# A change to a kernel

A Trainium2 kernel in raw Bass. Each change is traced through the code before it is run; then its result is given, and at the end why.

## The inputs

From the reference program:

~~~python
D_MODEL = 1024
BATCH = 1
SEQ = 512
DEPTH = 2
CHUNK = 64
SUB = 8
EPS = 1e-6
D_FF = 4 * D_MODEL
HALF_MIX = D_MODEL // 2
HG_DK = 128
HG_HEADS = HALF_MIX // 128
HG_DV = HALF_MIX // HG_HEADS
HG_KD = HG_HEADS * HG_DK
HG_VD = HG_HEADS * HG_DV
GLA_HEADS = HALF_MIX // 128
GLA_DV = HALF_MIX // GLA_HEADS
GLA_DK = GLA_DV // 2
GLA_KD = GLA_HEADS * GLA_DK
GLA_VD = GLA_HEADS * GLA_DV
GLA_GATE_RANK = 16
GLA_GATE_TEMP = 16.0
EVEN_SPLITS = (HG_KD, HG_KD, HG_VD, HG_VD, GLA_KD, GLA_KD, GLA_VD, GLA_VD, GLA_GATE_RANK)
EVEN_IN = 2 * HG_KD + 2 * HG_VD + 2 * GLA_KD + 2 * GLA_VD + GLA_GATE_RANK
EVEN_MIX = HG_VD + GLA_VD
MLA_HEADS = D_MODEL // 128
MLA_Q_RANK = 3 * D_MODEL // 8
MLA_KV_RANK = D_MODEL // 4
MLA_NOPE = 128
MLA_ROPE = 64
MLA_V = 128
ODD_SPLITS = (MLA_Q_RANK, MLA_KV_RANK, MLA_ROPE)
ODD_IN = MLA_Q_RANK + MLA_KV_RANK + MLA_ROPE
ROPE_THETA = 10000.0
Q_BLOCK = 128
MAX_POS_OFFSET = 8192
N_EVEN = (DEPTH + 1) // 2
N_ODD = DEPTH // 2
def setup_inputs(seed: int = 0) -> dict:
    key = jax.random.key(seed)
    ks = jax.random.split(key, 18)
    f32 = jnp.float32
    def dense(k, shape):
        return jax.random.normal(k, shape, f32) * shape[-2] ** -0.5
    def gain(k, shape):
        return 1.0 + 0.02 * jax.random.normal(k, shape, f32)
    x = jax.random.normal(ks[0], (BATCH, SEQ, D_MODEL), f32)
    offset = jax.random.randint(ks[1], (BATCH, 1), 0, MAX_POS_OFFSET, dtype=jnp.int32)
    positions = offset + jnp.arange(SEQ, dtype=jnp.int32)[None, :]
    return {
        'x': x,
        'positions': positions,
        'norm_gains': gain(ks[2], (DEPTH, 4, D_MODEL)),
        'ev_w_in': dense(ks[3], (N_EVEN, D_MODEL, EVEN_IN)),
        'hg_lb_table': 0.5 * jax.random.normal(ks[4], (N_EVEN + 1, HG_KD), f32),
        'gla_w_gate': dense(ks[5], (N_EVEN, GLA_GATE_RANK, GLA_KD)),
        'gla_b_gate': 0.1 * jax.random.normal(ks[6], (N_EVEN, GLA_KD), f32),
        'hg_out_norm': gain(ks[7], (N_EVEN, HG_DV)),
        'gla_out_norm': gain(ks[8], (N_EVEN, GLA_DV)),
        'ev_w_out': dense(ks[9], (N_EVEN, EVEN_MIX, D_MODEL)),
        'od_w_in': dense(ks[10], (N_ODD, D_MODEL, ODD_IN)),
        'mla_q_norm': gain(ks[11], (N_ODD, MLA_Q_RANK)),
        'mla_w_uq': dense(ks[12], (N_ODD, MLA_Q_RANK, MLA_HEADS * (MLA_NOPE + MLA_ROPE))),
        'mla_kv_norm': gain(ks[13], (N_ODD, MLA_KV_RANK)),
        'mla_w_ukv': dense(ks[14], (N_ODD, MLA_KV_RANK, MLA_HEADS * (MLA_NOPE + MLA_V))),
        'od_w_out': dense(ks[15], (N_ODD, MLA_HEADS * MLA_V, D_MODEL)),
        'mlp_w1': dense(ks[16], (DEPTH, D_MODEL, D_FF)),
        'mlp_w2': dense(ks[17], (DEPTH, D_FF, D_MODEL)),
    }
def setup_inputs(seed=0):
    import zlib
    import numpy as np
    out = dict(_drawn_inputs(seed))
    spreads = {}
    factors = {'hg_out_norm': 5.228, 'gla_out_norm': 5.345, 'mla_q_norm': 8.0, 'mla_kv_norm': 4.675}
    for name, (base, spread) in spreads.items():
        noise = np.random.default_rng([zlib.crc32(name.encode()), seed]).standard_normal(out[name].shape)
        drawn = base * np.exp(spread * noise) if base else spread * noise
        out[name] = __import__('jax').numpy.asarray(drawn.astype(out[name].dtype))
    for name, factor in factors.items():
        out[name] = (out[name] * factor).astype(out[name].dtype)
    return out
~~~

## The kernel

This version passes the check below. Parts that the changes do not touch are left out, as marked.

~~~python
from contextlib import ExitStack
import concourse.bass as bass
from concourse import mybir
ALU = mybir.AluOpType
ACT = mybir.ActivationFunctionType
F32 = mybir.dt.float32
F32R = mybir.dt.float32r
I32 = mybir.dt.int32
AX_X = mybir.AxisListType.X
P = 128
T = 512
D = 1024
KD = D // P
NT = T // P
F = 4 * D
GROUPS = F // D
EPS = 1e-6
EXP_MAX = -87.0
HEADS = 4
GLA_DK = 64
GATE_RANK = 16
GATE_TEMP = 16.0
LEVELS = 7
PAIRS = 7
Q_RANK_T, KV_RANK_T = 3, 2
MLA_HEADS = 8
NOPE, ROPE, VDIM = 128, 64, 128
SCALE = float(NOPE + ROPE) ** -0.5
MASKED = -1e30
HQ, HF, HI, HG, GQ, GK, GV, GR, GA = 0, 512, 1024, 1536, 2048, 2304, 2560, 3072, 3584
V_LB, V_BG, V_HGN, V_GLN, V_QN, V_KVN, V_ROWS = 64, 72, 74, 75, 76, 79, 81
STAGE, SPLIT = 2, 4
UNIT = KD * P
TWO_PI_A, TWO_PI_B, TWO_PI_C = 6.28125, 0.0019350051879882812, 3.0199159819567e-07
MAGIC = 12582912.0
PI_IN = 3.1415925
def trunk(nc, x, positions, norm_gains, ev_w_in, hg_lb_table, gla_w_gate, gla_b_gate, hg_out_norm,
          gla_out_norm, ev_w_out, od_w_in, mla_q_norm, mla_w_uq, mla_kv_norm, mla_w_ukv, od_w_out,
          mlp_w1, mlp_w2, rope_const, out):
    PACKS = [("gla", 0), ("gla", 1), ("hg", 0), ("hg", 1), ("hg", 2), ("hg", 3)]
    HEAD = [4, 5, 6, 7, 0, 1, 2, 3]
    PACK_OF = [0, 0, 1, 1, 2, 3, 4, 5]
    FIRST = [0, 2, 4, 5, 6, 7]
    def gate_col(o):
        return GR + (HEAD[o] - 4) * P if HEAD[o] >= 4 else HG + HEAD[o] * P
    def key_tiles(p):
        kind, a = PACKS[p]
        if kind == "gla":
            return [(("k", p), GK + a * P), (("q", p), GQ + a * P), (("z", p), None)]
        return [(("f", p), HF + a * P), (("q", p), HQ + a * P)]
    def value_tiles(p):
        kind, a = PACKS[p]
        return [(("v", o), (GV + (HEAD[o] - 4) * P) if kind == "gla" else HI + a * P)
                for o in range(8) if PACK_OF[o] == p]
    GATES = [(), (), (0, 1), (2, 3), (4,), (5,), (6, 7), ()]
    SLOTS = []
    for st in range(8):
        values = value_tiles(st - 1) if 1 <= st < 7 else []
        turned = [(("w", o), None) for (_, o), _ in values]
        keys = key_tiles(st) if st < 6 else []
        gates = [(("g", o), gate_col(o)) for o in GATES[st]]
        todo = values + (keys or gates)[:1] + turned + (keys + gates)[1:]
        items = [(st - 1, lv) for lv in range(LEVELS + 2)] if 1 <= st < 7 else []
        groups = [(o, c) for o in range(8) if PACK_OF[o] == st - 2 for c in range(NT)] if st >= 2 else []
        todo = todo or [(None, None)] * NT
        long_ = [i for i, (tile, col) in enumerate(todo) if col is not None or tile is None]
        n = len(long_)
        for i, (tile, col) in enumerate(todo):
            a, b = (long_.index(i), long_.index(i) + 1) if i in long_ else (0, 0)
            SLOTS.append((tile, col, items[a * len(items) // n:b * len(items) // n],
                          groups[a * len(groups) // n:b * len(groups) // n],
                          st if i == len(todo) - 1 and st < 6 else None))
    SLOTS += [(None, None, [], [], None)] * 4
    OUTPUTS, SQUARES, SUMS, MIXES = [[[] for _ in SLOTS] for _ in range(4)]
    pending = []
    for i, (tile, col, _, groups, _) in enumerate(SLOTS):
        if col is not None or tile is None:
            OUTPUTS[i] = pending
            pending = groups
            for o, c in OUTPUTS[i]:
                if c == NT - 1:
                    SQUARES[i].append(o)
    square_slot = [i for i in range(len(SLOTS)) for _ in SQUARES[i]] + [len(SLOTS) - 2]
    for o in range(8):
        gap = min(square_slot[o + 1] - square_slot[o], 3)
        MIXES[square_slot[o] + gap].append(o)
        SUMS[square_slot[o] + gap - 1].append(o)
    def rows(w, c0, c1):
        return w[:, c0:c1].rearrange("(k p) c -> p k c", p=P)
    units = []
    tile_of_unit = []
    tile_no = {}
    unit_no = {}
    def add_tile(name, unit=None):
        tile_no[name] = len(tile_no)
        if unit is not None:
            tile_of_unit[unit] = tile_no[name]
    def add_unit(name, loads):
        unit_no[name] = len(units)
        units.append(loads)
        tile_of_unit.append(None)
        return unit_no[name]
# ... lines 103 to 106 left out
    for tile, col, *_ in SLOTS:
        if tile is not None:
            add_tile(tile, None if col is None else add_unit(tile, [((KD, P), 0, P, rows(w, col, col + P))]))
    for m in range(KD):
        add_tile(("eo", m), add_unit(("eo", m), [((KD, P), 0, P, rows(ev_w_out[0], m * P, (m + 1) * P))]))
        add_tile(("x2", m))
    def add_mlp(layer):
        for g in range(GROUPS):
            for m in range(2 * KD):
                add_tile(("mlp", layer, g, m), add_unit(("mlp", layer, g, m), None))
# ... lines 117 to 156 left out
    def unit_size(u):
        return UNIT if units[u] is None else units[u][0][0][0] * units[u][0][0][1]
    with ExitStack() as ctx:
        def sb(name, shape, dt=F32, scope=ctx):
            return scope.enter_context(nc.sbuf_tensor(name, shape, dt))
        def sem(name):
            return ctx.enter_context(nc.semaphore(name))
# ... lines 164 to 206 left out
        GATE_SLOTS = 6
# ... lines 208 to 221 left out
        bank = [ctx.enter_context(nc.psum_tensor(f"bank{b}", [P, T], F32)) for b in range(2)]
        pp = [ctx.enter_context(nc.psum_tensor(f"pp{b}", [P, 8, P], F32)) for b in range(2)]
        po = ctx.enter_context(nc.psum_tensor("po", [P, T], F32))
        misc = ctx.enter_context(nc.psum_tensor("misc", [P, T], F32))
# ... lines 226 to 264 left out
        def says(name, s, value):
            read[tile_no[name]] = (s, value)
# ... lines 267 to 281 left out
        says(("ga", 0), ga_ready, 1)
        for (what, i) in [t for t, *_ in SLOTS if t is not None]:
            says((what, i), *{"f": (f_clamped, i - 1), "g": (gate_ready, i + 1), "q": (q_ready, i + 1),
                              "k": (k_ready, i + 1), "z": (z_read, i + 1), "v": (v_raw, i + 1), "w": (v_ready, i + 1)}[what])
        for k in range(KD):
            says(("x2", k), x2_ready, k + 1)
        def wait_read(eng, n):
            eng.wait_ge(*read[n])
        def wait_bank(eng, n, i=None):
            if i is None:
                if n >= 2:
                    wait_read(eng, n - 2)
            else:
                s, value = read[n - 2]
                eng.wait_ge(s, value + KD * (i - 1))
        def wait_tile(eng, n, i=0):
            eng.wait_ge(tile_done, n + 1 + 16 * i)
        def split_high(act, u, i=0):
            if u >= n_units:
                return
            act.wait_ge(stage_in[u % STAGE], loaded[u] + 16 * (16 // STAGE) * i)
            if u >= SPLIT:
                act.wait_ge(tile_done, tile_of_unit[u - SPLIT] + 1 + 16 * i)
            n = unit_size(u)
            nc.scalar.copy(w_hi[:, u % SPLIT, 0:n], stage[:, u % STAGE, 0:n]).then_inc(hi_ready, 1)
        def split_low(dve, u, i=0):
            if u >= n_units:
                return
            dve.wait_ge(hi_ready, u + 1 + 16 * i)
            n = unit_size(u)
            nc.vector.tensor_tensor(w_lo[:, u % SPLIT, 0:n], stage[:, u % STAGE, 0:n],
                                    w_hi[:, u % SPLIT, 0:n].bitcast(F32), ALU.subtract).then_inc(lo_ready, 1)
        AHEAD_HI, AHEAD_LO = SPLIT, SPLIT - 1
        class Chain:
            def __init__(self, eng, s):
                self.eng, self.sem, self.n = eng, s, 0
            def link(self, ins, i=0, per=0):
                self.n += 1
                ins.then_inc(self.sem, 1)
                self.eng.wait_ge(self.sem, self.n + per * i)
        def halves(ap, L):
            return ap.rearrange("p (b h j) -> p b h j", h=2, j=L)
        def gain(layer, n, k):
            c = (layer * 4 + n) * KD + k
            return vec[:, c:c + 1]
# ... lines 327 to 332 left out
            def stage_free(u, i=0):
                if u >= STAGE:
                    sp.wait_ge(hi_ready, u - STAGE + 1 + 16 * i)
                    sp.wait_ge(lo_ready, u - STAGE + 1 + 16 * i)
            def load(u):
                stage_free(u)
                for shape, c0, c1, src in units[u]:
                    size = shape[0] * shape[1]
                    slot = stage[:, u % STAGE, 0:size].rearrange("p (k c) -> p k c", k=shape[0])
                    if c0 is None:
                        dst = slot[:, c1, :].rearrange("p (h c) -> p h c", c=P)
                    else:
                        dst = slot[:, :, c0:c1]
                    sp.dma_start(dst, src).then_inc(stage_in[u % STAGE], 16)
# ... lines 347 to 373 left out
        def _(pool):
# ... lines 375 to 382 left out
            for lv in range(2, LEVELS):
                L = 64 >> lv
# ... lines 385 to 392 left out
            for p in range(len(PACKS)):
                pool.wait_ge(b_ready, p + 1)
                for lv in range(LEVELS + 1):
# ... lines 396 to 398 left out
                    L = 64 >> lv
                    if lv < LEVELS:
                        ref = halves(b_sb[:, :], L)[:, :, 0, L - 1:L]
                    else:
                        L = P // 2
                        ref = halves(b_sb[:, :], L)[:, :, 1, L - 1:L]
                    shape = [P, T // (2 * L), 2 * L]
                    nc.gpsimd.tensor_tensor(dec[:, item % 3, :].rearrange("p (b j) -> p b j", j=2 * L),
                                            b_sb[:, :].rearrange("p (b j) -> p b j", j=2 * L),
                                            ref.to_broadcast(shape), ALU.subtract).then_inc(d_ready, 1)
            pool.wait_ge(mix_ready, 8)
            pool.dma_start(x_tok[:, :, :], x[0].rearrange("(t p) d -> p t d", p=P)).then_inc(x_again, 16)
            pool.wait_ge(y_zero[0], 1)
            ch.link(nc.gpsimd.memset(mask_q[:, :], 0.0))
            ch.link(nc.gpsimd.memset(mask_k[:, :], 0.0))
            nc.gpsimd.memset(mask_q[0:1, 0:P // 2], MASKED).then_inc(consts_ready, 1)
            nc.gpsimd.memset(mask_k[0:1, P // 2:P], 1.0).then_inc(consts_ready, 1)
        @block.scalar
        def _(act):
            ch = Chain(act, act_chain)
            small = [(0, norm_gains.rearrange("l n (k p) -> (l n k) p", p=P)),
                     (V_LB, hg_lb_table.rearrange("r (h p) -> (r h) p", p=P)),
                     (V_BG, gla_b_gate.rearrange("e (k p) -> (e k) p", p=P)),
                     (V_HGN, hg_out_norm), (V_GLN, gla_out_norm),
                     (V_QN, mla_q_norm.rearrange("e (k p) -> (e k) p", p=P)),
                     (V_KVN, mla_kv_norm.rearrange("e (k p) -> (e k) p", p=P))]
            for r, src in small:
                act.dma_start(vrows[r:r + src.shape[0], :], src).then_inc(vec_in, 16)
            act.dma_start(w_gate[:, :], gla_w_gate[0]).then_inc(vec_in, 16)
            act.dma_start(ropec[:, :], rope_const).then_inc(vec_in, 16)
            def inv_rms(src, width, slot, ready):
                ch.link(nc.scalar.activation(rinv[:, slot, :], src, ACT.Ln, bias=eps[:, 0:1], scale=1.0 / width))
                nc.scalar.activation(rinv[:, slot, :], rinv[:, slot, :], ACT.Exp, scale=-0.5).then_inc(ready, 1)
            def pre_norm(j, xs, hs):
                for k in range(KD):
                    act.wait_ge(x_ready, xs + k + 1)
                    if k >= 2:
                        act.wait_ge(sq_used[j], k - 1)
                    nc.scalar.activation(sq[:, k % 2, :], xT[:, k, :], ACT.Square).then_inc(sq_ready[j], 1)
                act.wait_ge(sq_used[j], KD)
                inv_rms(misc[:, :], D, 0, r_ready[j])
                for k in range(KD):
                    act.wait_ge(h_f32, hs + k + 1)
                    nc.scalar.copy(h_hi[:, k, :], tmp[:, k % 2, :]).then_inc(h_high, 1)
            def y_square(j, ys, m):
                act.wait_ge(y_ready[j], ys + m + 1)
                if m >= 2:
                    act.wait_ge(sq_used[j], m - 1)
                nc.scalar.activation(sq[:, m % 2, :], y[:, m, :], ACT.Square).then_inc(sq_ready[j], 1)
            def post_norm(j):
                act.wait_ge(sq_used[j], KD)
                inv_rms(misc[:, :], D, 1, r_ready[j])
            def pump(u, i=0):
                split_high(act, u + AHEAD_HI, i)
            nc.scalar.preload_act_table_set("natural_log_exp_and_others")
            act.wait_ge(consts_ready, 4)
            act.wait_ge(vec_ready, 2)
            nc.scalar.activation(lbt[:, 1:3, :], lbt[:, 1:3, :], ACT.Exp).then_inc(vec_ready, 1)
            for u in range(AHEAD_HI):
                split_high(act, u)
            pre_norm(0, 0, 0)
            n = tile_no[("ga", 0)]
            wait_tile(act, n)
            nc.scalar.copy(ga_t[:, :], bank[n % 2][0:GATE_RANK, :]).then_inc(ga_ready, 1)
            pump(unit_no[("ga", 0)])
            def decay(p, lv):
                s = 1.0 if PACKS[p][0] == "hg" else 1.0 / GATE_TEMP
                item = p * (LEVELS + 2) + lv
                d = dec[:, item % 3, :]
                if lv <= LEVELS:
                    act.wait_ge(d_ready, p * (LEVELS + 1) + lv + 1)
                if lv < LEVELS:
                    v = halves(d, 64 >> lv)
                    nc.scalar.activation(v[:, :, 0, :], v[:, :, 0, :], ACT.Exp, scale=-s).then_inc(e_ready, 1)
                    nc.scalar.activation(v[:, :, 1, :], v[:, :, 1, :], ACT.Exp, scale=s).then_inc(e_ready, 1)
                elif lv == LEVELS:
                    nc.scalar.activation(d, d, ACT.Exp, scale=-s).then_inc(e_ready, 1)
                    if p >= 2:
                        act.wait_ge(state_ready, p - 1)
                    last = b_sb[:, :].rearrange("p (c j) -> p c j", j=P)[:, :, P - 1]
                    nc.scalar.activation(e_last[:, p % 2, :], last, ACT.Exp, scale=s).then_inc(e_ready, 1)
                else:
                    act.wait_ge(xl_ready, item - 2)
                    nc.scalar.activation(d, b_sb[:, :], ACT.Exp, scale=s).then_inc(e_ready, 1)
            def sigmoid(t, clamped, ready):
                act.wait_ge(*clamped)
                ch.link(nc.scalar.activation(t, t, ACT.Exp, scale=-1.0))
                ch.link(nc.scalar.activation(t, t, ACT.Ln, bias=1.0))
                nc.scalar.activation(t, t, ACT.Exp, scale=-1.0).then_inc(ready, 1)
            def evacuate(what, i):
                n = tile_no[(what, i)]
                ps = bank[n % 2][:, :]
                wait_tile(act, n)
                if what in ("q", "k") and i >= 3:
                    act.wait_ge(p_done, NT * FIRST[i - 2])
                if what == "f":
# ... lines 495 to 520 left out
            def head_square(o):
                act.wait_ge(o_done, o + 1)
                if o >= 1:
                    act.wait_ge(o_sum, o)
                    act.wait_ge(mix_ready, o)
                nc.scalar.activation(sq[:, 0, :], po[:, :], ACT.Square).then_inc(o_sq, 1)
                nc.scalar.activation(sq[:, 1, :], po[:, :], ACT.Copy).then_inc(o_read, 1)
            def head_norm(o):
                act.wait_ge(o_sum, o + 1)
                if o >= 1:
                    act.wait_ge(mix_f32, o)
                inv_rms(misc[:, :], P, 0, o_rinv)
            def head_high(o):
                act.wait_ge(mix_f32, o + 1)
                nc.scalar.copy(a_hi[:, HEAD[o], :], sq[:, 1, :]).then_inc(mix_high, 1)
            for i, (tile, col, items, groups, end) in enumerate(SLOTS):
                if tile is not None:
                    evacuate(*tile)
                    if col is not None:
                        pump(unit_no[tile])
                for p, lv in items:
# ... lines 542 to 548 left out
                for o, c in groups:
                    p = PACK_OF[o]
                    if c == 0 and FIRST[p] == o:
                        act.wait_ge(ket_done, p + 1)
                        nc.scalar.activation(ke_t[:, :, :].rearrange("p c d -> p (c d)"), misc[:, 0:(NT - 1) * P],
                                             ACT.Copy).then_inc(ket_ready, 1)
            def linear_out(name, j):
                for m in range(KD):
                    if m >= 1:
                        y_square(j, 0, m - 1)
                    wait_tile(act, tile_no[(name, m)])
                    pump(unit_no[(name, m)])
                y_square(j, 0, KD - 1)
                post_norm(j)
            linear_out("eo", 1)
            pre_norm(2, KD, KD)
            def mlp(layer, j):
                n0, u0 = tile_no[("mlp", layer, 0, 0)], unit_no[("mlp", layer, 0, 0)]
                def group(i, last):
                    for m in range(2 * KD):
                        n = n0 + m
                        wait_tile(act, n, i)
                        if m < KD:
                            if m >= 2:
                                act.wait_ge(hid_f32[layer], m - 1 + KD * i)
                            nc.scalar.activation(sq[:, m % 2, :], bank[n % 2][:, :], ACT.Relu).then_inc(relu_ready[layer], 1)
                        if not last or m < 2 * KD - AHEAD_HI or layer == 0:
                            pump(u0 + m, i)
                        if m < KD:
                            act.wait_ge(hid_f32[layer], m + 1 + KD * i)
                            nc.scalar.copy(a_hi[:, m, :], tmp[:, m % 2, :]).then_inc(hid_high[layer], 1)
                        elif last and m > KD:
                            y_square(j, (GROUPS - 1) * KD, m - KD - 1)
                with act.Fori(0, GROUPS - 1) as i:
                    group(i, False)
                group(GROUPS - 1, True)
                y_square(j, (GROUPS - 1) * KD, KD - 1)
                post_norm(j)
            mlp(0, 3)
            pre_norm(4, 2 * KD, 2 * KD)
            for m in range(5):
                n = tile_no[("oi", m)]
# ... lines 591 to 619 left out
            def q_evacuate(a):
                if a == 1:
                    act.wait_ge(rope_ready, 1)
                for hh in range(2):
                    n = tile_no[("qn", a, hh)]
                    wait_tile(act, n)
                    nc.scalar.activation(qn[:, a % 2, hh, :], bank[n % 2][:, :], ACT.Copy,
                                         scale=SCALE).then_inc(qn_ready, 1)
                pump(unit_no[("qn", a)])
                wait_tile(act, tile_no[("qr", a, 1)])
                pump(unit_no[("qr", a)])
            def att_out(h):
                act.wait_ge(pv_done, h + 1)
                nc.scalar.copy(a_hi[:, h, :], po[:, :]).then_inc(att_high, 1)
            q_evacuate(0)
            for j in range(4 * MLA_HEADS + 2):
                if j % 8 == 0 and j // 8 + 1 < MLA_HEADS // 2:
                    q_evacuate(j // 8 + 1)
                if j < 4 * MLA_HEADS:
                    width = (j % 4 + 1) * P
                    act.wait_ge(nmax_ready, j + 1)
                    nc.scalar.activation(prob[:, j % 3, 0:width], s_bank[j % 3][:, 0:width], ACT.Exp,
                                         bias=stat[:, 0, j:j + 1], accum_out=stat[:, 1, j:j + 1]).then_inc(prob_exp, 1)
                if j >= 6 and j % 4 == 2:
                    att_out(j // 4 - 1)
            att_out(MLA_HEADS - 1)
            linear_out("oo", 5)
            pre_norm(6, 3 * KD, 3 * KD + 5)
            mlp(1, 7)
        @block.vector
        def _(dve):
            ch = Chain(dve, dve_chain)
            def pump(u, i=0):
                split_low(dve, u + AHEAD_LO, i)
            def pre_norm(j, layer, which, hs):
                dve.wait_ge(r_ready[j], 1)
                for k in range(KD + 1):
                    if 2 <= k < KD:
                        dve.wait_ge(h_ready, hs + k - 1)
                    if k < KD:
                        nc.vector.scalar_tensor_tensor(out=tmp[:, k % 2, :], in0=xT[:, k, :], scalar=gain(layer, which, k),
                                                       in1=rinv[:, 0, :], op0=ALU.mult, op1=ALU.mult).then_inc(h_f32, 1)
                    if k >= 1:
                        dve.wait_ge(h_high, hs + k)
                        nc.vector.tensor_tensor(h_lo[:, k - 1, :], tmp[:, (k - 1) % 2, :],
                                                h_hi[:, k - 1, :].bitcast(F32), ALU.subtract).then_inc(h_ready, 1)
                dve.wait_ge(h_ready, hs + KD)
            def post_norm(j, layer, which):
                dve.wait_ge(r_ready[j], 1)
                for k in range(KD):
                    ch.link(nc.vector.scalar_tensor_tensor(out=y[:, k, :], in0=y[:, k, :], scalar=gain(layer, which, k),
                                                           in1=rinv[:, 1, :], op0=ALU.mult, op1=ALU.mult))
                    nc.vector.tensor_tensor(xT[:, k, :], xT[:, k, :], y[:, k, :], ALU.add).then_inc(x_ready, 1)
            dve.wait_ge(vec_done, 1)
            nc.vector.tensor_copy(vec[:, :], misc[:, 0:V_ROWS]).then_inc(vec_ready, 1)
            dve.wait_ge(vec_ready, 1)
            t0, t1 = vec[:, V_LB:V_LB + HEADS], vec[:, V_LB + HEADS:V_LB + 2 * HEADS]
            ch.link(nc.vector.tensor_tensor(lbt[:, 0, :], t0, t1, ALU.max))
            ch.link(nc.vector.tensor_tensor(lbt[:, 1, :], t0, lbt[:, 0, :], ALU.subtract))
            nc.vector.tensor_tensor(lbt[:, 2, :], t1, lbt[:, 0, :], ALU.subtract).then_inc(vec_ready, 1)
            dve.wait_ge(vec_ready, 3)
            ch.link(nc.vector.tensor_tensor(lbt[:, 0, :], lbt[:, 1, :], lbt[:, 2, :], ALU.add))
            ch.link(nc.vector.reciprocal(lbt[:, 3, :], lbt[:, 0, :]))
            ch.link(nc.vector.tensor_tensor(lbt[:, 4, :], lbt[:, 1, :], lbt[:, 3, :], ALU.mult))
            ch.link(nc.vector.tensor_scalar(lbt[:, 5, :], lbt[:, 4, :], -1.0, 1.0, ALU.mult, ALU.add))
            for b in range(2):
                nc.vector.memset(pp[b][:, 0, :], 0.0).then_inc(p_zero, 1)
            for k in range(KD):
                n = tile_no[("x", k)]
                wait_tile(dve, n)
                nc.vector.tensor_copy(xT[:, k, :], bank[n % 2][:, :]).then_inc(x_ready, 1)
            for u in range(AHEAD_LO):
                split_low(dve, u)
            pre_norm(0, 0, 0, 0)
            wait_tile(dve, tile_no[("ga", 0)])
            pump(unit_no[("ga", 0)])
            def decayed(p, lv):
                item = p * (LEVELS + 2) + lv
                q, k, e, x_ = qs[p % 3], ks[p % 3], dec[:, item % 3, :], xls[p % 2]
                done = p * (2 * LEVELS + 3) + 2 * lv
                dve.wait_ge(e_ready, done + 2 if lv <= LEVELS else done + 1)
                if lv < LEVELS:
                    L = 64 >> lv
                    nc.vector.tensor_tensor(halves(x_[:, lv, :], L)[:, :, 0, :], halves(k, L)[:, :, 0, :],
                                            halves(e, L)[:, :, 0, :], ALU.mult)
                    nc.vector.tensor_tensor(halves(x_[:, lv, :], L)[:, :, 1, :], halves(q, L)[:, :, 1, :],
                                            halves(e, L)[:, :, 1, :], ALU.mult).then_inc(xl_ready, 1)
                elif lv == LEVELS:
                    if p >= 1:
                        dve.wait_ge(ket_done, p)
                    nc.vector.tensor_tensor(ke[:, :], k, e, ALU.mult).then_inc(xl_ready, 1)
                else:
                    if p >= 2:
                        dve.wait_ge(o_done, FIRST[p - 1])
                    nc.vector.tensor_tensor(qes[p % 2], q, e, ALU.mult).then_inc(xl_ready, 1)
            def clamp(what, i):
                n = tile_no[(what, i)]
                wait_tile(dve, n)
                if what == "f":
                    dve.wait_ge(b_ready, i)
                    nc.vector.tensor_scalar(t_f[:, :], bank[n % 2][:, :], EXP_MAX, None, ALU.max).then_inc(f_clamped, 1)
                else:
                    dve.wait_ge(f_gate, 2)
                    if i >= 1:
                        dve.wait_ge(gate_ready, i)
                    nc.vector.tensor_scalar(t_g[:, :], bank[n % 2][:, :], EXP_MAX, None, ALU.max).then_inc(g_clamped, 1)
# ... lines 726 to 745 left out
            def cumulate(p):
                dve.wait_ge(f_log, p + 1)
                dve.wait_ge(f_gate, p + 1)
                for c in range(NT):
                    s = slice(c * P, (c + 1) * P)
                    ins = nc.vector.tensor_tensor_scan(b_sb[:, s], ones[:, :], t_f[:, s], 0.0, ALU.mult, ALU.add)
                ins.then_inc(b_ready, 1)
            def head_gate(o):
                dve.wait_ge(o_rinv, o + 1)
                g = V_HGN if HEAD[o] < 4 else V_GLN
                ch.link(nc.vector.scalar_tensor_tensor(out=sq[:, 1, :], in0=sq[:, 1, :], scalar=vec[:, g:g + 1],
                                                       in1=rinv[:, 0, :], op0=ALU.mult, op1=ALU.mult))
                dve.wait_ge(gate_ready, o + 1)
                nc.vector.tensor_tensor(sq[:, 1, :], sq[:, 1, :], y[:, o % GATE_SLOTS, :], ALU.mult).then_inc(mix_f32, 1)
            def head_low(o):
                dve.wait_ge(mix_high, o + 1)
                nc.vector.tensor_tensor(a_lo[:, HEAD[o], :], sq[:, 1, :], a_hi[:, HEAD[o], :].bitcast(F32),
                                        ALU.subtract).then_inc(mix_ready, 1)
            def update_state(p):
                dve.wait_ge(kv_done, p + 1)
                kv = misc[:, 0:(NT - 1) * P].rearrange("p (c d) -> p c d", c=NT - 1)
                ch.link(nc.vector.tensor_copy(state[:, 0, :], kv[:, 0, :]))
                for cc in range(1, NT - 1):
                    ins = nc.vector.scalar_tensor_tensor(
                        out=state[:, cc, :], in0=state[:, cc - 1, :], scalar=e_last[:, p % 2, cc:cc + 1],
                        in1=kv[:, cc, :], op0=ALU.mult, op1=ALU.add)
                    if cc < NT - 2:
                        ch.link(ins)
                ins.then_inc(state_ready, 1)
            def group(o, c):
# ... lines 776 to 783 left out
                nc.vector.tensor_reduce(a_sb[:, idx % 4, :], pm.rearrange("p (l t) -> p t l", l=PAIRS),
                                        AX_X, ALU.add).then_inc(a_ready, 1)
                if c == 1 and FIRST[PACK_OF[o]] == o:
                    update_state(PACK_OF[o])
            for i, (tile, col, items, groups, end) in enumerate(SLOTS):
                if tile is not None:
                    if tile[0] in "fg":
                        clamp(*tile)
                    if col is not None:
                        wait_tile(dve, tile_no[tile])
                        pump(unit_no[tile])
# ... lines 795 to 797 left out
                for p, lv in items:
                    decayed(p, lv)
                if end is not None:
                    cumulate(end)
                for o in MIXES[i]:
# ... lines 803 to 805 left out
            def linear_out(name, j):
                for m in range(KD):
                    n = tile_no[(name, m)]
                    wait_tile(dve, n)
                    nc.vector.tensor_copy(y[:, m, :], bank[n % 2][:, :]).then_inc(y_ready[j], 1)
                    pump(unit_no[(name, m)])
                    if name == "eo":
                        n = tile_no[("x2", m)]
                        wait_tile(dve, n)
                        nc.vector.tensor_copy(xT[:, m, :], bank[n % 2][:, :]).then_inc(x2_ready, 1)
            def mlp(layer, j):
# ... lines 817 to 819 left out
                def group(i, last):
                    for m in range(2 * KD):
# ... lines 822 to 828 left out
                        else:
                            wait_tile(dve, n, i)
                            nc.vector.tensor_tensor(y[:, m - KD, :], y[:, m - KD, :], bank[n % 2][:, :],
                                                    ALU.add).then_inc(y_ready[j], 1)
                        if not last or m < 2 * KD - AHEAD_LO or layer == 0:
                            pump(u0 + m, i)
                        if m < KD:
# ... lines 836 to 838 left out
                with dve.Fori(0, GROUPS - 1) as i:
                    group(i, False)
                group(GROUPS - 1, True)
            linear_out("eo", 1)
            dve.wait_ge(x2_ready, KD)
            post_norm(1, 0, 1)
            pre_norm(2, 0, 2, KD)
            mlp(0, 3)
            post_norm(3, 0, 3)
            pre_norm(4, 1, 0, 2 * KD)
            dve.wait_ge(pos_in, 16)
            ch.link(nc.vector.tensor_copy(ang[:, :], pos_i))
# ... lines 851 to 885 left out
            def rotate(n_plain, n_swapped, scale, dst, ready, done):
                wait_tile(dve, n_plain)
                nc.vector.scalar_tensor_tensor(out=dst, in0=bank[n_plain % 2][:, :], scalar=scale, in1=cosd[:, :],
                                               op0=ALU.mult, op1=ALU.mult).then_inc(rot_read, 1)
                wait_tile(dve, n_swapped)
                if done:
                    dve.wait_ge(ready, done)
                nc.vector.scalar_tensor_tensor(out=ang[:, :], in0=bank[n_swapped % 2][:, :], scalar=scale, in1=sind[:, :],
                                               op0=ALU.mult, op1=ALU.mult).then_inc(rot_read, 1)
                wait_read(dve, n_swapped)
                nc.vector.tensor_tensor(dst, dst, ang[:, :], ALU.add).then_inc(ready, 1)
# ... lines 897 to 911 left out
            def q_evacuate(a):
                wait_tile(dve, tile_no[("qn", a, 1)])
                pump(unit_no[("qn", a)])
                rotate(tile_no[("qr", a, 0)], tile_no[("qr", a, 1)], SCALE, qr[:, a % 2, :], qr_ready, a)
                pump(unit_no[("qr", a)])
            def att_out(h):
                dve.wait_ge(att_high, h + 1)
                nc.vector.tensor_tensor(a_lo[:, h, :], po[:, :], a_hi[:, h, :].bitcast(F32),
                                        ALU.subtract).then_inc(att_ready, 1)
            dve.wait_ge(rope_ready, 1)
            q_evacuate(0)
            for j in range(4 * MLA_HEADS + 2):
                if j % 8 == 0 and j // 8 + 1 < MLA_HEADS // 2:
                    q_evacuate(j // 8 + 1)
                if j < 4 * MLA_HEADS:
                    width = (j % 4 + 1) * P
                    dve.wait_ge(s_done, j + 1)
                    nc.vector.tensor_reduce(stat[:, 0, j:j + 1], s_bank[j % 3][:, 0:width], AX_X, ALU.max,
                                            negate=True).then_inc(nmax_ready, 1)
                if 1 <= j <= 4 * MLA_HEADS:
                    i = j - 1
# ... lines 933 to 937 left out
                if j >= 2:
# ... lines 939 to 941 left out
                    nc.vector.tensor_copy(p_t[:, 0:qb + 1, qb * P:(qb + 1) * P],
                                          t_bank[i % 2][:, 0:qb + 1, :]).then_inc(pt_ready, 1)
                if j >= 6 and j % 4 == 2:
                    att_out(j // 4 - 1)
            att_out(MLA_HEADS - 1)
            linear_out("oo", 5)
            post_norm(5, 1, 1)
            pre_norm(6, 1, 2, 3 * KD + 5)
            mlp(1, 7)
            post_norm(7, 1, 3)
# ... lines 952 to 956 left out
        def _(pe):
            def mm3(dst, wh, wl, xh, xl_, first, last):
                nc.tensor.matmul(dst, wh, xl_, start=first, stop=False)
                nc.tensor.matmul(dst, wl, xh, start=False, stop=False)
                return nc.tensor.matmul(dst, wh, xh, start=False, stop=last)
            def slot(u, cols):
                n = unit_size(u)
                return (w_hi[:, u % SPLIT, 0:n].rearrange("p (k c) -> p k c", c=cols),
                        w_lo[:, u % SPLIT, 0:n].rearrange("p (k c) -> p k c", c=cols))
            def feature_tile(u, n, src_hi, src_lo, ready=None, base=0, i=None, kt=KD, k0=0, cols=P, c0=0, width=P, order=None):
                wh, wl = slot(u, cols)
                pe.wait_ge(lo_ready, u + 1 + (0 if i is None else 16 * (i - 1)))
                wait_bank(pe, n, i)
                for j, k in enumerate(order or range(kt)):
                    if ready is not None:
                        pe.wait_ge(ready, base + j + 1)
                    c = slice(c0, c0 + width)
                    ins = mm3(bank[n % 2][0:width, :], wh[:, k, c], wl[:, k, c], src_hi[:, k0 + k, :],
                              src_lo[:, k0 + k, :], j == 0, j == kt - 1)
                ins.then_inc(tile_done, 1)
            def sum_squares(j, k, total=KD, dst=misc, first=None, last=None):
                pe.wait_ge(sq_ready[j], k + 1)
                nc.tensor.matmul(dst[:, :], ones[:, :], sq[:, k % 2, :], start=(k == 0 if first is None else first),
                                 stop=(k == total - 1 if last is None else last)).then_inc(sq_used[j], 1)
            def norm_sums(j):
                for k in range(KD):
                    sum_squares(j, k)
# ... lines 984 to 997 left out
            def project(tile, col):
                n = tile_no[tile]
                what, i = tile
                if what == "z":
                    pe.wait_ge(ga_ready, 1)
                    wait_bank(pe, n)
                    nc.tensor.matmul(bank[n % 2][:, :], w_gate[:, i * P:(i + 1) * P], ga_t[:, :], start=True,
                                     stop=True).then_inc(tile_done, 1)
                    return
                if what == "w":
# ... lines 1008 to 1015 left out
            def head_rows(o):
                w_ = P if HEAD[o] < 4 else GLA_DK
                first = (o - FIRST[PACK_OF[o]]) * w_
                return slice(first, first + w_)
            def pairs(o, c):
                p, idx, r, s = PACK_OF[o], o * NT + c, head_rows(o), slice(c * P, (c + 1) * P)
# ... lines 1022 to 1026 left out
                for lv in range(2):
                    L = 64 >> lv
                    for b in range(0, P, 2 * L):
                        nc.tensor.matmul(pp[idx % 2][b:b + L, 0, b + L:b + 2 * L], xls[p % 2][r, lv, c * P + b:c * P + b + L],
                                         xls[p % 2][r, lv, c * P + b + L:c * P + b + 2 * L], start=True, stop=True)
                for lv in range(2, LEVELS):
                    nc.tensor.matmul(pp[idx % 2][:, lv - 1, :], xls[p % 2][r, lv, s], xls[p % 2][r, lv, s],
                                     start=True, stop=True)
                nc.tensor.matmul(pp[idx % 2][:, PAIRS - 1, :], ks[p % 3][r, s], qs[p % 3][r, s], start=True,
                                 stop=True).then_inc(p_done, 1)
            def outputs(o, c):
                p, idx, r, s = PACK_OF[o], o * NT + c, head_rows(o), slice(c * P, (c + 1) * P)
# ... lines 1039 to 1042 left out
                pe.wait_ge(a_ready, idx + 1)
                ins = nc.tensor.matmul(po[:, s], vbuf[:, o % 4, s], a_sb[:, idx % 4, :], start=True, stop=(c == 0))
                if c >= 1:
                    pe.wait_ge(state_ready, p + 1)
                    ins = nc.tensor.matmul(po[:, s], state[r, c - 1, :], qes[p % 2][r, s], start=False, stop=True)
                if c == NT - 1:
                    ins.then_inc(o_done, 1)
            misc_read = []
            def head_sum(o):
                pe.wait_ge(o_sq, o + 1)
                pe.wait_ge(*misc_read[-1])
                misc_read.append((o_rinv, o + 1))
                nc.tensor.matmul(misc[:, :], ones[:, :], sq[:, 0, :], start=True, stop=True).then_inc(o_sum, 1)
            def transpose_keys(p):
                pe.wait_ge(xl_ready, (p + 1) * (LEVELS + 2))
                if misc_read:
                    pe.wait_ge(*misc_read[-1])
                misc_read.append((ket_ready, p + 1))
                for c in range(NT - 1):
                    ins = nc.tensor.transpose(misc[:, c * P:(c + 1) * P], ke[:, c * P:(c + 1) * P], ident[:, :])
                ins.then_inc(ket_done, 1)
            def chunk_states(p):
                heads = [o for o in range(8) if PACK_OF[o] == p]
                pe.wait_ge(ket_ready, p + 1)
                pe.wait_ge(v_ready, heads[-1] + 1)
                pe.wait_ge(*misc_read[-1])
                misc_read.append((state_ready, p + 1))
                for c in range(NT - 1):
                    s = slice(c * P, (c + 1) * P)
                    for o in heads:
                        r = head_rows(o)
                        ins = nc.tensor.matmul(misc[r, s], ke_t[:, c, r], vbuf[:, o % 4, s], start=True, stop=True)
                ins.then_inc(kv_done, 1)
            for i, (tile, col, items, groups, end) in enumerate(SLOTS):
# ... lines 1077 to 1089 left out
            def linear_out(name, j, ready):
# ... lines 1091 to 1103 left out
                sum_squares(j, KD - 1)
            def mlp(layer, j, hs):
                n0, u0 = tile_no[("mlp", layer, 0, 0)], unit_no[("mlp", layer, 0, 0)]
                def group(g, i=None, last=False):
                    n, u = n0 + 2 * KD * g, u0 + 2 * KD * g
                    for m in range(KD):
                        feature_tile(u + m, n + m, h_hi, h_lo, h_ready if g == 0 and m == 0 else None, hs, i)
                    for m in range(KD, 2 * KD):
                        ready = hid_ready[layer] if m == KD else None
                        feature_tile(u + m, n + m, a_hi, a_lo, ready, KD * (g if i is None else i), i)
                        if last and m > KD:
                            sum_squares(j, m - KD - 1)
# ... lines 1116 to 1150 left out
            def project_q(a):
                for what in ("qn", "qr"):
                    for hh in range(2):
                        feature_tile(unit_no[(what, a)], tile_no[(what, a, hh)], h_hi, h_lo,
                                     h_ready if a == 0 else None, 3 * KD + 2, kt=Q_RANK_T, cols=2 * P, c0=hh * P)
            def scores(j):
# ... lines 1157 to 1169 left out
                nc.tensor.matmul(dst[:, width - P:width], mask_q[:, :], mask_k[:, :], start=False,
                                 stop=True).then_inc(s_done, 1)
            def transposes(j):
                pe.wait_ge(prob_ready, j + 1)
                if j >= 2:
                    pe.wait_ge(pt_ready, j - 1)
                for kb in range(j % 4 + 1):
                    ins = nc.tensor.transpose(t_bank[j % 2][:, kb, :], prob[:, j % 3, kb * P:(kb + 1) * P], ident[:, :])
                ins.then_inc(pt_done, 1)
            def values(h):
                pe.wait_ge(pt_ready, 4 * h + 4)
                if h >= 1:
                    pe.wait_ge(att_ready, h)
                for kb in range(NT):
                    ins = nc.tensor.matmul(po[:, kb * P:T], v_tok[:, kb, h * P:(h + 1) * P], p_t[:, kb, kb * P:T],
                                           start=(kb == 0), stop=(kb == NT - 1))
                ins.then_inc(pv_done, 1)
# ... lines 1187 to 1213 left out
_INS = ["x", "positions", "norm_gains", "ev_w_in", "hg_lb_table", "gla_w_gate", "gla_b_gate", "hg_out_norm",
        "gla_out_norm", "ev_w_out", "od_w_in", "mla_q_norm", "mla_w_uq", "mla_kv_norm", "mla_w_ukv", "od_w_out",
        "mlp_w1", "mlp_w2"]
def kernel(**inputs):
# ... lines 1218 to 1222 left out
    rope_const = np.stack([np.tile(inv_freq, 4), np.tile(sign, 2)], axis=1).astype(np.float32)
# ... lines 1224 to 1226 left out
    args = [nc.dram_tensor(n, a.shape, mybir.dt.from_np(a.dtype), kind="ExternalInput").ap() for n, a in arrays.items()]
    out = nc.dram_tensor("out_0", (1, T, D), F32, kind="ExternalOutput").ap()
# ... lines 1229 to 1232 left out
~~~

## The check

Each version is built for the chip and then run in the instruction-level simulator with its race detector on. The run must end, and the outputs must be finite and agree with the reference within bounds. A version can fail by a data race, a semaphore race, a deadlock, NaN or inf, wrong values, a read of memory that it has not written, or a refusal by the build. The simulator fills memory that was never written with NaN and refuses most reads of bytes that still belong to an earlier tile. The race detector takes semaphore waits and drains, with what follows from them, as order. Queue order serves between TensorE's matmuls and transposes, except in the row-tile case below; on another engine it does not order a compute instruction's write after an earlier compute instruction's read, whatever the distance. It also counts as data races, when nothing orders them, two engines on one PSUM bank and 32-partition quadrant, reads included; two matmuls from different row tiles of one tiling mode into one bank and quadrant; and two Pool instructions in which different Q7 cores both read or both write the same 16 partitions, the cores being counted from each operand's start partition. A wait on an engine's compute instruction covers its earlier compute instructions. Most reads of SBUF or PSUM bytes last written under another tensor's name are refused, padding included.

## Change 1, to the kernel above

~~~diff
--- before.py
+++ after.py
@@ -52,17 +52,19 @@
         kind, a = PACKS[p]
         return [(("v", o), (GV + (HEAD[o] - 4) * P) if kind == "gla" else HI + a * P)
                 for o in range(8) if PACK_OF[o] == p]
-    GATES = [(), (), (0, 1), (2, 3), (4,), (5,), (6, 7), ()]
+    GATES = [(), (), (0, 1), (2, 3), (), (4,), (5,), (6, 7)]
     SLOTS = []
     for st in range(8):
         values = value_tiles(st - 1) if 1 <= st < 7 else []
         turned = [(("w", o), None) for (_, o), _ in values]
         keys = key_tiles(st) if st < 6 else []
         gates = [(("g", o), gate_col(o)) for o in GATES[st]]
-        todo = values + (keys or gates)[:1] + turned + (keys + gates)[1:]
+        first = (keys or gates)[:1]
+        todo = values + first + turned + [t for t in gates + keys if t not in first]
         items = [(st - 1, lv) for lv in range(LEVELS + 2)] if 1 <= st < 7 else []
         groups = [(o, c) for o in range(8) if PACK_OF[o] == st - 2 for c in range(NT)] if st >= 2 else []
-        todo = todo or [(None, None)] * NT
+        if st == 7:
+            todo += [(None, None)] * 2
         long_ = [i for i, (tile, col) in enumerate(todo) if col is not None or tile is None]
         n = len(long_)
         for i, (tile, col) in enumerate(todo):
@@ -429,14 +431,18 @@
             def inv_rms(src, width, slot, ready):
                 ch.link(nc.scalar.activation(rinv[:, slot, :], src, ACT.Ln, bias=eps[:, 0:1], scale=1.0 / width))
                 nc.scalar.activation(rinv[:, slot, :], rinv[:, slot, :], ACT.Exp, scale=-0.5).then_inc(ready, 1)
-            def pre_norm(j, xs, hs):
+            def pre_norm(j, xs, hs, split_first=False):
                 for k in range(KD):
                     act.wait_ge(x_ready, xs + k + 1)
                     if k >= 2:
                         act.wait_ge(sq_used[j], k - 1)
                     nc.scalar.activation(sq[:, k % 2, :], xT[:, k, :], ACT.Square).then_inc(sq_ready[j], 1)
+                    if split_first and k == KD // 2:
+                        split_high(act, 0)
                 act.wait_ge(sq_used[j], KD)
                 inv_rms(misc[:, :], D, 0, r_ready[j])
+                for u in range(1, AHEAD_HI if split_first else 0):
+                    split_high(act, u)
                 for k in range(KD):
                     act.wait_ge(h_f32, hs + k + 1)
                     nc.scalar.copy(h_hi[:, k, :], tmp[:, k % 2, :]).then_inc(h_high, 1)
@@ -454,9 +460,7 @@
             act.wait_ge(consts_ready, 4)
             act.wait_ge(vec_ready, 2)
             nc.scalar.activation(lbt[:, 1:3, :], lbt[:, 1:3, :], ACT.Exp).then_inc(vec_ready, 1)
-            for u in range(AHEAD_HI):
-                split_high(act, u)
-            pre_norm(0, 0, 0)
+            pre_norm(0, 0, 0, split_first=True)
             n = tile_no[("ga", 0)]
             wait_tile(act, n)
             nc.scalar.copy(ga_t[:, :], bank[n % 2][0:GATE_RANK, :]).then_inc(ga_ready, 1)
@@ -688,9 +692,10 @@
                 n = tile_no[("x", k)]
                 wait_tile(dve, n)
                 nc.vector.tensor_copy(xT[:, k, :], bank[n % 2][:, :]).then_inc(x_ready, 1)
-            for u in range(AHEAD_LO):
+            split_low(dve, 0)
+            pre_norm(0, 0, 0, 0)
+            for u in range(1, AHEAD_LO):
                 split_low(dve, u)
-            pre_norm(0, 0, 0, 0)
             wait_tile(dve, tile_no[("ga", 0)])
             pump(unit_no[("ga", 0)])
             def decayed(p, lv):
~~~

### Trace

1. The diff, hunk by hunk.
- Hunk 1: `GATES` moves gates 4, 5, 6 and 7 one stage later. Gates now come before the remaining keys, and stage 7 gets two empty slots instead of `NT` fallback slots. This alters `SLOTS`, tile and unit order, bank parity, and the spread of `items`, `groups`, `SQUARES`, `SUMS` and `MIXES`.
- Hunk 2: ACT `pre_norm` gains `split_first`. It issues `split_high(act, 0)` after square k=4, and `split_high` 1..3 between `inv_rms` and the `h_hi` copies. It touches `stage`, `w_hi`, `stage_in` and `hi_ready`.
- Hunk 3: the ACT loop of four `split_high` calls before `pre_norm(0, ...)` is removed.
- Hunk 4: DVE now runs `split_low(dve, 0)`, then `pre_norm(0, 0, 0, 0)`, then `split_low` 1 and 2. It touches `w_lo`, `stage`, `lo_ready`, `h_f32` and `h_ready`.

2. Slots of hunk 1 by hand.
- Stage 0: k0, q0, z0 (slots 0-2).
- Stage 1: v0, v1, k1, w0, w1, q1, z1 (3-9).
- Stage 2: v2, v3, f2, w2, w3, g0, g1, q2 (10-17).
- Stage 3: v4, f3, w4, g2, g3, q3 (18-23).
- Stage 4: v5, f4, w5, q4 (24-27).
- Stage 5: v6, f5, w6, g4, q5 (28-32).
- Stage 6: v7, g5, w7 (33-35).
- Stage 7: g6, g7 and two empty slots (36-39). Four more empty slots follow (40-43).

3. Does any head need its gate before the gate is projected? Spreading the groups and shifting by one long slot gives `square_slot` = 15, 18, 22, 24, 28, 33, 36, 40, then 42. With gaps capped at 3, `MIXES` fall at 18, 21, 24, 27, 31, 36, 39, 42. Gates 0..7 sit at slots 15, 16, 21, 22, 31, 34, 36, 37. The tight one is head 4, with gate and mix both in slot 31. On DVE `clamp(*tile)` precedes `for o in MIXES[i]`, and on ACT `evacuate(*tile)` opens the slot. Part of `evacuate` is left out, but the printed order puts the gate's clamp before its consumer, so no inversion shows.

4. Does `y[:, o % GATE_SLOTS, :]` get overwritten early? Gate 6 reuses slot 0, at slot 36. Gate 0 is consumed by `head_gate(0)` in slot 18. Gate 7 reuses slot 1 at slot 37, and head 1 mixed at slot 21. Postponing the gates widens this distance.

5. Where do the first chunks of a pack fall in stage 6? Only v7 and g5 are long, so n=2. Slot 33 gets `items[0:4]` of pack 5 and `groups[0:2]`, which are (6,0) and (6,1). Before the change n was 3, giving three items and (6,0) alone.
- ACT does the items in slot 33 first, lv 0..3, and only then the `ke_t` copy that increments `ket_ready` to 5.
- `decay(5, 3)` uses `dec[:, 48 % 3, :]`, the slot of item 45, read by DVE's `decayed(5, 0)`.
- DVE's `group(6, 1)` runs `update_state(4)`, which waits `kv_done` 5, and PE's `chunk_states(4)` waits `ket_ready` 5.
If DVE runs its groups ahead of its items and Pool waits for the slot's reader, this is a cycle. The DVE loop over groups and Pool's wait are both in left-out lines, so it stays a strong suspicion.

6. Hunk 2, first call. `split_high(act, 0)` sits after the k=4 square. It waits only for `stage_in[0]`, and u=0 is below `SPLIT`. SP's load(0) has no `stage_free` wait since 0 < `STAGE`. The squares need `x_ready` 5, and DVE produces all eight `x_ready` before `split_low(dve, 0)`. So `hi_ready` reaches 1, `split_low(dve, 0)` passes, and `lo_ready` reaches 1. No cycle here.

7. Next, ACT waits `sq_used[0]` 8, runs `inv_rms`, and increments `r_ready[0]`. DVE's `pre_norm` passes `dve.wait_ge(r_ready[j], 1)`. At k=0 it writes `tmp` 0 and `h_f32` becomes 1. At k=1 it writes `tmp` 1, `h_f32` becomes 2, then `dve.wait_ge(h_high, hs + k)` needs `h_high` 1.

8. What must ACT do before `h_high` becomes 1? The loop `for u in range(1, AHEAD_HI if split_first else 0)` has `AHEAD_HI` = `SPLIT` = 4, so u = 1, 2, 3.
- u=1: stage slot 1, load(1) has no `stage_free` wait. Passes, and `hi_ready` is 2.
- u=2: stage slot 0. SP's load(2) waits `hi_ready` 1 and `lo_ready` 1, both met by step 6. Passes, and `hi_ready` is 3.
- u=3: stage slot 1. `act.wait_ge(stage_in[u % STAGE], loaded[u] ...)` needs load(3). SP's `stage_free(3)` waits `hi_ready` 2, met, and `sp.wait_ge(lo_ready, u - STAGE + 1 + 16 * i)`, which is `lo_ready` 2.

9. Who raises `lo_ready` to 2? Only `split_low` increments it. On DVE `split_low(dve, 0)` gave 1. The next is `split_low(dve, 1)` in `for u in range(1, AHEAD_LO)`, now after `pre_norm(0, 0, 0, 0)`. That `pre_norm` is held at k=1 by `h_high` 1. The `h_hi` copy on ACT comes after the three `split_high` calls. The cycle is:
- ACT `split_high(3)` waits for load(3).
- SP load(3) waits for `lo_ready` 2.
- DVE `split_low(1)` is behind `pre_norm`, waiting for `h_high` 1.
- ACT's first `h_hi` copy is behind `split_high(3)`.

10. Can anything bypass it? Could `loaded[3]` be satisfied by load(1)'s increments? The assignment of `loaded` is left out, but load(3) posts its own increments of 16 to `stage_in[1]`, and a threshold excluding them would make the passing version read unfilled data. A queue also cannot jump its own waits; the Trainium skill describes the ScalarE and VectorE queues as strict FIFO. In the old order DVE ran `split_low` 0..2 before `pre_norm` while ACT ran its four splits, so load(3) was freed. The removed order was what carried this dependency.

11. Does a race come earlier? Up to this point, `w_hi` slots 0..2 are first writes and `stage` reuse goes through `hi_ready` and `lo_ready`. `misc` is read by ACT after `sq_used` 8. Nothing unordered shows among the startup accesses.

12. The startup cycle of step 9 rests on printed waits apart from the `loaded` threshold, and no timing escapes it. It lies before the slot loop, so it precedes the possible stage 6 cycle of step 5. The forecast is a hang during the first pre-norm, with ACT, SP and DVE waiting on one another.

Verdict before the run: it deadlocks (chance of passing: 2 in 100).

### Result

The version deadlocked.

~~~text
DeadlockException: Deadlock detected!
simulate(): machine quiescent with 70 timeline(s) still parked — deadlock:
  core 0 I-2454: parked on SemWait { wait: SyncWait { sync_type: semaphore, id: 151, ant_name: Some("h_high"), wait_mode: sem_ge_imm, wait_value: Some(1), wait_reg: None }, receive_overhead_ns: 7 }
  core 0 I-4402: parked on SemWait { wait: SyncWait { sync_type: semaphore, id: 152, ant_name: Some("h_ready"), wait_mode: sem_ge_imm, wait_value: Some(1), wait_reg: None }, receive_overhead_ns: 29 }
[cut]
~~~

## Trying a fix

Step 9: `h_high` 1 is DVE's `pre_norm` wait; `h_ready` 1 is its consumer's; the cut message hides ACT. `split_high(3)` must follow the `h_hi` copies. Step 5's likely stage 6 cycle is also mended: gate 6 returns there, giving slot 33 three items and one group.

~~~diff
--- before.py
+++ after.py
@@ -53,5 +53,5 @@
         return [(("v", o), (GV + (HEAD[o] - 4) * P) if kind == "gla" else HI + a * P)
                 for o in range(8) if PACK_OF[o] == p]
-    GATES = [(), (), (0, 1), (2, 3), (), (4,), (5,), (6, 7)]
+    GATES = [(), (), (0, 1), (2, 3), (), (4,), (5, 6), (7,)]
     SLOTS = []
     for st in range(8):
@@ -442,9 +442,11 @@
                 act.wait_ge(sq_used[j], KD)
                 inv_rms(misc[:, :], D, 0, r_ready[j])
-                for u in range(1, AHEAD_HI if split_first else 0):
+                for u in range(1, AHEAD_HI - 1 if split_first else 0):
                     split_high(act, u)
                 for k in range(KD):
                     act.wait_ge(h_f32, hs + k + 1)
                     nc.scalar.copy(h_hi[:, k, :], tmp[:, k % 2, :]).then_inc(h_high, 1)
+                if split_first:
+                    split_high(act, AHEAD_HI - 1)
             def y_square(j, ys, m):
                 act.wait_ge(y_ready[j], ys + m + 1)
~~~

Units 1 and 2 need only `lo_ready` 1, so the `h_hi` copies run, DVE leaves `pre_norm`, and `split_low(1)` frees load(3). Tile order and slot count stay those of change 1. Moving gate 6 shifts head 6's square and mix to slots 37 and 40, and slot 39 takes two groups. Left-out waits in the slot loop are the main risk, since the startup hang hid that loop. Chance of passing: 82 in 100.

The patched version passed the check.

The run confirms that start-up no longer hangs; the patched version was not run on a chip. Moving `split_high(3)` behind the copies cures that cycle, keeping the other splits where change 1 put them. The `GATES` hunk rests on left-out DVE and Pool lines, and no run tested it alone. It returns gate 6 to stage 6, but its tile stays in slot 36, as in change 1; what changes is how the items and groups are spread over the slots. Ordering DVE's `split_low(1)` before its `pre_norm` was another place to mend.

## Why change 1 failed

The rule comes from the code: with `STAGE` = 2, load u needs low split u-2. Before the change DVE issued low splits 0 to 2 ahead of its `pre_norm`, so no load of the first four units depended on the norm's handshake. A chip would hang too: these are real semaphore waits, and the Trainium skill's page on debugging hangs names unsatisfiable waits as a cause.

The trace in hindsight. Steps 8 and 9 decided it, and they hold. One side remark is false: step 4 says that postponing the gates widens the distance, but that holds only for gate 6 (slot 35 before, 36 after). Gate 7 is at slot 37 and head 1 mixes at slot 21 both before and after, so that distance is unchanged, and the reuse is still far off. The slot numbers, `square_slot` and `MIXES` of steps 2 and 3 recount as written. Steps 8 to 10 lean on the left-out assignment of `loaded` and on SP's left-out calls of `load`; the results agree with them. The suspicion in step 5 rests on left-out DVE and Pool lines. The failing run stopped before the slot loop, and the patched version spreads stage 6 differently, so neither run shows whether that cycle was real.

To carry over. When staged weight splits are moved across a norm that hands data between two engines, list for each split the load it needs and the earlier low split that frees that stage slot. Check that this low split is not queued behind a handshake which the waiting engine must still answer.
